# A change to a kernel

A Trainium2 kernel in Tile for eight cores. Each change is traced through the code before it is run; then its result is given, and at the end why.

## The inputs

From the reference program:

~~~python
D_MODEL = 1024
BATCH = 1
SEQ = 1024
DEPTH = 1
CHUNK = 64
Q_BLOCK = 128
HEAD_DIM = 64
MIX_WIDTH = D_MODEL
A_WIDTH = MIX_WIDTH // 2
B_WIDTH = MIX_WIDTH - A_WIDTH
A_HEADS = A_WIDTH // HEAD_DIM
B_HEADS = B_WIDTH // HEAD_DIM
KV_LATENT = 128
IDX_HEADS = 4
IDX_DIM = 32
TOPK_MAX = 256
NUM_BUCKETS = 32
MAX_DISTANCE = 128
ROPE_BASE = 10000.0
RMS_EPS = 1e-6
GN_EPS = 1e-5
FFN_HIDDEN = ((-(-(8 * D_MODEL) // 3) + 255) // 256) * 256
IN_SIZES = [A_WIDTH, KV_LATENT, IDX_HEADS * IDX_DIM, IDX_DIM, IDX_HEADS,
            B_WIDTH, B_WIDTH, B_WIDTH, B_WIDTH]
IN_WIDTH = sum(IN_SIZES)
IN_OFFSETS = [int(o) for o in np.cumsum(IN_SIZES)[:-1]]
kernel_name = "hybrid_dsa_retention_chunk_causal"
_drawn_inputs = setup_float32
def setup_float32(seed: int = 0) -> dict:
    key = jax.random.key(0)
    ks = jax.random.split(key, 20)
    f32 = jnp.float32
    def nrm(k, shape, fan_in):
        return jax.random.normal(k, shape, f32) * fan_in ** -0.5
    def gain(k, shape):
        return 1.0 + 0.02 * jax.random.normal(k, shape, f32)
    return {
        "x": jax.random.normal(ks[0], (BATCH, SEQ, D_MODEL), f32),
        "norm1_w": gain(ks[1], (DEPTH, D_MODEL)),
        "w_in": nrm(ks[2], (DEPTH, D_MODEL, IN_WIDTH), D_MODEL),
        "q_norm_w": gain(ks[3], (DEPTH, HEAD_DIM)),
        "k_norm_w": gain(ks[4], (DEPTH, HEAD_DIM)),
        "kv_norm_w": gain(ks[5], (DEPTH, KV_LATENT)),
        "w_uk": nrm(ks[6], (DEPTH, KV_LATENT, HEAD_DIM), KV_LATENT),
        "w_uv": nrm(ks[7], (DEPTH, KV_LATENT, HEAD_DIM), KV_LATENT),
        "rel_bias": 0.1 * jax.random.normal(ks[8], (NUM_BUCKETS, A_HEADS), f32),
        "ret_gn_w": gain(ks[9], (DEPTH, B_WIDTH)),
        "ret_gn_b": 0.02 * jax.random.normal(ks[10], (DEPTH, B_WIDTH), f32),
        "w_out": nrm(ks[11], (DEPTH, MIX_WIDTH, D_MODEL), MIX_WIDTH),
        "norm2_w": gain(ks[12], (DEPTH, D_MODEL)),
        "w_gate": nrm(ks[13], (DEPTH, D_MODEL, FFN_HIDDEN), D_MODEL),
        "w_up": nrm(ks[14], (DEPTH, D_MODEL, FFN_HIDDEN), D_MODEL),
        "w_down": nrm(ks[15], (DEPTH, FFN_HIDDEN, D_MODEL), FFN_HIDDEN),
    }
def setup_float32(seed=0):
    import zlib
    import numpy as np
    out = dict(_drawn_inputs(seed))
    spreads = {}
    factors = {'q_norm_w': 8.0,
     'k_norm_w': 8.0,
     'kv_norm_w': 8.0,
     'rel_bias': 8.0,
     'ret_gn_w': 31.586,
     'ret_gn_b': 29.857,
     'norm2_w': 13.065}
    for name, (base, spread) in spreads.items():
        noise = np.random.default_rng([zlib.crc32(name.encode()), seed]).standard_normal(out[name].shape)
        drawn = base * np.exp(spread * noise) if base else spread * noise
        out[name] = __import__('jax').numpy.asarray(drawn.astype(out[name].dtype))
    for name, factor in factors.items():
        out[name] = (out[name] * factor).astype(out[name].dtype)
    return out
def setup_inputs():
    return {k: jnp.asarray(v).astype(jnp.bfloat16) for k, v in setup_float32(0).items()}
~~~

## The kernel

This version passes the check below. Parts that the changes do not touch are left out, as marked.

~~~python
import numpy as np
import ml_dtypes
import concourse.bass as bass
import concourse.tile as tile
from concourse import mybir
A = mybir.AluOpType
F = mybir.ActivationFunctionType
AX = mybir.AxisListType
f32 = mybir.dt.float32
bf16 = mybir.dt.bfloat16
RG = [list(range(8))]
EPS = 1e-6
GN_EPS = 1e-5
NEG = -1.0e30
BAD = -1.0e9
RAMP = 0.9e-24
NPASS = 9
NF = 2816
def input_shard_spec():
    return {"x": (None, ("core_a", "core_b", "hbm"), None)}
def _tables():
    p = np.arange(128)
# ... lines 23 to 49 left out
    ident = np.eye(128)
    i = np.arange(128)
    D = np.zeros((128, 8, 128))
    for h in range(8):
        D[:, h] = np.where(i[None] >= p[:, None], np.exp((i[None] - p[:, None]).clip(0) * lg[h]), 0) / 8.0
    QD = np.zeros((128, 4, 128))
    for pr in range(4):
# ... lines 57 to 69 left out
def kernel(tc, ins, outs):
    nc = tc.nc
    V, S, G, T, SP = nc.vector, nc.scalar, nc.gpsimd, nc.tensor, nc.sync
# ... lines 73 to 77 left out
    tb_d = nc.dram_tensor("t_bias", [8, 768], bf16, kind="Internal")
    w_in = ins["w_in"][0].rearrange("(k p) n -> p k n", p=128)
    w_out = ins["w_out"][0].rearrange("(k p) n -> p k n", p=128)
    w_g = ins["w_gate"][0].rearrange("(k p) n -> p k n", p=128)
    w_u = ins["w_up"][0].rearrange("(k p) n -> p k n", p=128)
    w_d = ins["w_down"][0].rearrange("(k p) n -> p k n", p=128)
    def bvec(name, n):
        ap = ins[name]
        return bass.AP(ap.tensor if hasattr(ap, "tensor") else ap, 0, [[0, 128], [1, n]])
    def dep(a, b, sync=True):
        tc.add_manual_dep(
            a.ins, b.ins.name,
            mybir.DependencyInfo(
                mybir.DependencyClass.Sync if sync else mybir.DependencyClass.NoSync,
                mybir.DependencyReason.DATA), reason="order")
    with tc.sbuf_pool(name="wbig", bufs=1) as WP, tc.sbuf_pool(name="per", bufs=1) as P, \
            tc.sbuf_pool(name="wk", bufs=2) as K, tc.psum_pool(name="ps", bufs=1) as PS:
        def pa(name):
            return PS.tile([128, 1024], f32, name=name, tag="A", bufs=2)
        def pb(name, shape, dt=f32):
            return PS.tile(shape, dt, name=name, tag="B", bufs=2)
        def pr_(name, shape, dt=f32):
            return PS.tile(shape, dt, name=name, tag="R", bufs=2)
        NT = [(0, 512), (512, 1024), (1024, 1536), (1536, 2048), (2048, 2560), (2560, 2816)]
        U0 = 45632
        O0 = U0 + 45056
        WIN = WP.tile([128, 8, 2852], bf16, name="WIN", offset=0)
        WOUT = WP.tile([128, 8, 1024], bf16, name="WOUT", offset=O0)
        WU = [WP.tile([128, 8, b - a], bf16, name="WU%d" % i, offset=U0 + i * 8192) for i, (a, b) in enumerate(NT)]
        WG = [WP.tile([128, 8, b - a], bf16, name="WG%d" % i, offset=i * 8192) for i, (a, b) in enumerate(NT)]
        WD = [WP.tile([128, min(4, 22 - 4 * j), 1024], bf16, name="WD%d" % j, offset=(j // 2) * 8192 + (U0 if j % 2 else 0))
              for j in range(6)]
        LB = WP.tile([128, 8, 1024], bf16, name="LB", offset=24576)
        PC = [(0, 512), (512, 768), (768, 1024)]
        EVO = [WP.tile([128, 8, b - a], bf16, name="EVO%d" % i, offset=O0 + a * 16) for i, (a, b) in enumerate(PC)]
        pid_sp = SP.partition_id()
        pid_v = V.partition_id()
        def rsq(out, in0, add, tmp, n=1):
            V.tensor_scalar(out=tmp, in0=in0, scalar1=add, scalar2=None, op0=A.add)
            G.tensor_tensor(out=out, in0=tmp, in1=mh[:, 0:n], op=A.pow)
        last = [None]
        def ld(out, in_, gate=None):
            d = SP.dma_start(out=out, in_=in_)
            if last[0] is not None:
                dep(d, last[0], False)
            if gate is not None:
                dep(d, gate)
            last[0] = d
            return d
        def ldw(src, a, b, gate=None):
            return ld(WIN[:, :, a:b], src[:, :, a:b], gate)
        x = P.tile([128, 1024], bf16, name="x")
        ld(x[:], ins["x"][0])
        cb = P.tile([128, 1792], bf16, name="cb")
        cbi = P.tile([128, 128], bf16, name="cbi")
        S.dma_start(out=cbi[:], in_=cb_d[:, 0:128])
        vec = P.tile([17, 128], bf16, name="vec")
        S.dma_start(out=vec[0:8, :], in_=ins["norm1_w"][0].rearrange("(k p) -> k p", p=128))
        S.dma_start(out=vec[16:17, :], in_=ins["kv_norm_w"][0:1, :])
        mh = P.tile([128, 8], f32, name="mh")
        V.memset(mh[:], -0.5)
        act0 = P.tile([128, 1], f32, name="act0")
        S.activation(out=act0[:], in_=mh[:, 0:1], func=F.Exp)
        ldw(w_in, 512, 804)
        ld(vec[8:16, :], ins["norm2_w"][0].rearrange("(k p) -> k p", p=128))
        wkv = P.tile([128, 128], bf16, name="wkv")
        ld(wkv[:, 0:64], ins["w_uk"][0])
        ld(wkv[:, 64:128], ins["w_uv"][0])
        knw = P.tile([128, 64], bf16, name="knw")
        ld(knw[:], bvec("k_norm_w", 64))
        rb = P.tile([32, 8], bf16, name="rb")
        ld(rb[:], ins["rel_bias"][:, :])
        oh = K.tile([32, 768], bf16, name="oh", tag="zf2")
        ld(oh[:], oh_d[:, :])
        ldw(w_in, 0, 512)
        qnw = P.tile([128, 64], bf16, name="qnw")
        ld(qnw[:], bvec("q_norm_w", 64))
        per = P.tile([128, 144], f32, name="per")
        ld(per[:], per_d[bass.ds(pid_sp * 128, 128), :])
        base = K.tile([128, 1024], f32, name="base", tag="sc")
        ld(base[:], base_d[bass.ds(pid_sp * 128, 128), :])
        ident = cbi[:]
        flip = cb[:, 128:256]
        Dt = cb[:, 256:1280]
        QDt = cb[:, 1280:1792]
        EVIK = P.tile([96, 15, 128], bf16, name="EVIK", tag="evik")
        EVK = P.tile([128, 15, 194], bf16, name="EVK", tag="evk")
        EVU = P.tile([128, 8, 256], bf16, name="EVU", tag="evu")
        wz = K.tile([128, 512], bf16, name="wz", tag="pe")
        V.memset(wz[:], 0.0)
        ones = P.tile([128, 8], bf16, name="ones")
# ... lines 169 to 171 left out
        skv = P.tile([128, 194], bf16, name="skv")
        kaug = P.tile([128, 128], bf16, name="kaug")
        qaug = P.tile([128, 8, 128], bf16, name="qaug")
# ... lines 175 to 180 left out
        junk = K.tile([128, 1024], bf16, name="junk", tag="junk", bufs=1)
        st = P.tile([128, 64], f32, name="st")
        pvec = pr_("pvec", [128, 17], bf16)
        T.transpose(pvec[:], vec[:], ident[0:17, 0:17])
        nv = P.tile([128, 17], f32, name="nv")
        V.tensor_copy(out=nv[:], in_=pvec[:])
# ... lines 187 to 189 left out
        hi = [P.tile([128, 2, 128], bf16, name="hi%d" % k) for k in range(4)]
        lo = [P.tile([128, 2, 128], bf16, name="lo%d" % k) for k in range(4)]
        for k in range(4):
            xtf = K.tile([128, 2, 128], f32, name="xtf", tag="rt%d" % (1 + k % 2))
# ... lines 194 to 196 left out
            V.tensor_tensor(out=lo[k][:], in0=xtf[:], in1=hi[k][:], op=A.subtract)
        S.activation(out=junk[:], in_=x[:], func=F.Square, scale=1.0 / 32, accum_out=st[:, 0:1])
        rstd = st[:, 1:2]
        epsv = st[:, 2:3]
        rsq(rstd, st[:, 0:1], EPS, st[:, 12:13])
        V.tensor_scalar(out=epsv, in0=st[:, 0:1], scalar1=EPS, scalar2=EPS, op0=A.add, op1=A.mult)
        def xs(k, both=True):
            return ([hi[k // 2][:, k % 2, :], lo[k // 2][:, k % 2, :]] if both else [hi[k // 2][:, k % 2, :]])
        def zmm(ps, a, b, both):
            for k in range(8):
                l = xs(k, both)
                for i, src in enumerate(l):
                    m = T.matmul(ps, lhsT=src, rhs=WIN[:, k, a:b], start=(k == 0 and i == 0), stop=(k == 7 and i == len(l) - 1))
                    if k == 0 and i == 0:
                        first = m
            return first
# ... lines 213 to 219 left out
        cth = P.tile([128, 2, 128], bf16, name="cth")
        S.activation(out=cth[:, 0, :], in_=pct[:], func=F.Copy, scale=nv[:, 16:17])
        V.scalar_tensor_tensor(out=cth[:, 1, :], in0=pct[:], scalar=nv[:, 16:17], in1=cth[:, 0, :], op0=A.mult, op1=A.subtract)
        ikaug = P.tile([128, 96], bf16, name="ikaug")
        S.activation(out=ikaug[:, 0:64].rearrange("p (a b) -> p a b", a=2), in_=zi[:, 128:160].unsqueeze(1).to_broadcast([128, 2, 32]),
                     func=F.Copy, scale=rstd)
        V.scalar_tensor_tensor(out=ikaug[:, 64:96], in0=zi[:, 128:160], scalar=rstd, in1=ikaug[:, 0:32], op0=A.mult, op1=A.subtract)
        pik = pr_("pik", [96, 128], bf16)
        T.transpose(pik[:], ikaug[:], ident)
        sik = P.tile([96, 128], bf16, name="sik")
        V.tensor_copy(out=sik[:], in_=pik[:])
# ... lines 231 to 233 left out
        csq = P.tile([128, 128], bf16, name="csq")
        S.activation(out=csq[:], in_=pct[:], func=F.Square, scale=128.0 ** -0.5)
        T.matmul(pkv[:, 128:129], lhsT=csq[:], rhs=ones[:, 0:1], start=True, stop=True)
        V.tensor_scalar(out=st[:, 4:5], in0=pkv[:, 128:129], scalar1=epsv, scalar2=EPS, op0=A.add, op1=A.mult)
        rsq(st[:, 5:6], pkv[:, 128:129], epsv, st[:, 13:14])
        S.activation(out=junk[:, 128:192], in_=pkv[:, 0:64], func=F.Square, scale=0.125, accum_out=st[:, 6:7])
        rsq(st[:, 8:9], st[:, 6:7], st[:, 4:5], st[:, 14:15])
        V.scalar_tensor_tensor(out=kaug[:, 1:65], in0=pkv[:, 0:64], scalar=st[:, 8:9], in1=knw[:], op0=A.mult, op1=A.mult)
        V.scalar_tensor_tensor(out=kaug[:, 65:128], in0=pkv[:, 0:63], scalar=st[:, 8:9], in1=knw[:, 0:63], op0=A.mult, op1=A.mult)
        pkt = pr_("pkt", [128, 128], bf16)
        T.transpose(pkt[:], kaug[:], ident)
        V.tensor_copy(out=skv[:, 0:128], in_=pkt[:])
        S.activation(out=skv[:, 128:192], in_=pkv[:, 64:128], func=F.Copy, scale=st[:, 5:6])
        ziq = P.tile([128, 164], f32, name="ziq")
        S.copy(out=ziq[:], in_=zi[:])
        iqaug = P.tile([128, 4, 96], bf16, name="iqaug")
        iqv = ziq[:, 0:128].rearrange("p (h d) -> p h d", h=4)
        S.copy(out=iqaug[:, :, 0:32], in_=iqv)
        S.copy(out=iqaug[:, :, 64:96], in_=iqv)
        V.tensor_tensor(out=iqaug[:, :, 32:64], in0=iqv, in1=iqaug[:, :, 0:32], op=A.subtract)
# ... lines 254 to 256 left out
        iqT = P.tile([96, 4, 128], bf16, name="iqT", tag="iqT")
        S.copy(out=iqT[:], in_=piq[:])
        iw = ziq[:, 160:164]
        iwp = P.tile([128, 8], f32, name="iwp")
        V.tensor_scalar(out=iwp[:, 0:4], in0=iw, scalar1=0.0, scalar2=None, op0=A.max)
        V.tensor_scalar(out=iwp[:, 4:8], in0=iw, scalar1=0.0, scalar2=None, op0=A.min)
        sT_ = K.tile([8, 768], bf16, name="sT_", tag="zf2")
# ... lines 264 to 278 left out
        BQ = P.tile([128, 8, 256], bf16, name="BQ")
        BK = P.tile([128, 2, 8, 128], bf16, name="BK")
        tbt = tb_d[:, :].tensor
        ld(BQ[:], bass.AP(tbt, 0, [[1, 128], [768, 8], [1, 256]]))
        for s in range(2):
            ld(BK[:, s, :, :], bass.AP(tbt, 384 + 128 - 128 * s, [[1, 128], [768, 8], [1, 128]]))
        ldw(w_in, 804, 1316, trig1)
        ldw(w_in, 2340, 2852, trig1)
        def zcol(a, ps, both=False):
            return zmm(ps, a, a + 512, both)
        zqp = pa("zqp")
        zq = zqp[:, 0:512]
        zcol(0, zq, True)
        sq = K.tile([128, 512], f32, name="sq", tag="zf")
        S.activation(out=sq[:], in_=zq, func=F.Square, scale=0.125)
        qs = P.tile([128, 24], f32, name="qs")
        V.tensor_reduce(out=qs[:, 0:8], in_=sq[:].rearrange("p (h d) -> p h d", h=8), axis=AX.X, op=A.add)
        rsq(qs[:, 16:24], qs[:, 0:8], epsv, qs[:, 8:16], 8)
        qw8 = P.tile([128, 64], f32, name="qw8")
        V.tensor_scalar(out=qw8[:], in0=qnw[:], scalar1=0.125, scalar2=None, op0=A.mult)
        q1 = K.tile([128, 8, 64], f32, name="q1", tag="zf")
        V.tensor_tensor(out=q1[:], in0=zq.rearrange("p (h d) -> p h d", h=8),
                        in1=qs[:, 16:24].unsqueeze(2).to_broadcast([128, 8, 64]), op=A.mult)
        q2 = K.tile([128, 8, 64], f32, name="q2", tag="zf")
        G.tensor_tensor(out=q2[:], in0=q1[:], in1=qw8[:].unsqueeze(1).to_broadcast([128, 8, 64]), op=A.mult)
        S.copy(out=qaug[:, :, 1:65], in_=q2[:])
        G.tensor_tensor(out=qaug[:, :, 65:128], in0=q2[:, :, 0:63], in1=qaug[:, :, 1:64], op=A.subtract)
        qT = [P.tile([128, 2, 128], bf16, name="qT%d" % i, tag="qT%d" % i) for i in range(4)]
        pqt = pb("pqt", [128, 8, 128], bf16)
        for h in range(8):
            T.transpose(pqt[:, h, :], qaug[:, h, :], ident)
        for i in range(4):
            S.copy(out=qT[i][:], in_=pqt[:, 2 * i:2 * i + 2, :])
        ikw = P.tile([96, 8, 128], bf16, name="ikw", tag="ikw")
        V.tensor_copy(out=ikw[:], in_=EVIK[:, bass.ds(pid_v, 8), :])
        ikwf = ikw[:].rearrange("p a b -> p (a b)")
        kw = P.tile([128, 8, 128], bf16, name="kw")
        vw = P.tile([128, 8, 66], bf16, name="vw", tag="vw")
        kwf = kw[:].rearrange("p a b -> p (a b)")
        ss = P.tile([128, 64], f32, name="ss")
        sc = base
        for h in range(4):
# ... lines 321 to 323 left out
            rl = K.tile([128, 1024], f32, name="rl", tag="f4")
# ... lines 325 to 330 left out
            s2t = K.tile([128, 1024], f32, name="s2t", tag="sc")
            V.scalar_tensor_tensor(out=s2t[:], in0=rl[:], scalar=iw[:, h:h + 1], in1=sc[:], op0=A.mult, op1=A.add)
            sc = s2t
        ng, gk, wid, mid = (ss[:, 14 + i:15 + i] for i in range(4))
        invw, nmid, nmid1 = (ss[:, 18 + i:19 + i] for i in range(3))
        u = K.tile([128, 1024], f32, name="u", tag="f4")
        V.tensor_scalar(out=u[:], in0=sc[:], scalar1=gk, scalar2=ng, op0=A.mult, op1=A.max)
        V.reciprocal(out=invw, in_=wid)
        V.scalar_tensor_tensor(out=nmid, in0=mid, scalar=-1.0, in1=invw, op0=A.mult, op1=A.mult)
        V.tensor_scalar(out=nmid1, in0=nmid, scalar1=1.0, scalar2=None, op0=A.add)
        sp = K.tile([128, 1024], f32, name="sp", tag="sc")
        V.scalar_tensor_tensor(out=sp[:], in0=u[:], scalar=0.0, in1=sc[:], op0=A.min, op1=A.add)
        s16 = P.tile([128, 1024], bf16, name="s16", tag="s16")
        V.tensor_scalar(out=s16[:], in0=sp[:], scalar1=invw, scalar2=nmid, op0=A.mult, op1=A.add)
        nsp = K.tile([128, 1024], f32, name="nsp", tag="f4")
        S.activation(out=nsp[:], in_=sp[:], func=F.Identity, scale=invw, bias=nmid1)
        mjunk = P.tile([128, 1024], bf16, name="mjunk", tag="mjunk")
        tt = P.tile([128, 2 * NPASS + 2], f32, name="tt")
        ab = P.tile([128, 2 * NPASS + 2], f32, name="ab")
        pm2 = P.tile([128, 2 * NPASS], f32, name="pm2")
# ... lines 351 to 366 left out
        ms = K.tile([128, 1024], f32, name="ms", tag="sc")
        V.scalar_tensor_tensor(out=ms[:], in0=s16[:], scalar=hi_t, in1=nsp[:], op0=A.is_lt, op1=A.mult)
        pen = ss[:, 24:24 + NPASS]
        V.tensor_scalar(out=pen, in0=cc_, scalar1=0.0, scalar2=-2000.0, op0=A.is_ge, op1=A.mult)
        V.tensor_tensor_reduce(out=ss[:, 36:36 + NPASS], in0=cc_, in1=pen, scale=1.0, scalar=-6.5, op0=A.add, op1=A.max, accum_out=ss[:, 22:23])
        mx8 = P.tile([128, 8], f32, name="mx8")
        V.max(out=mx8[:], in_=ms[:])
        oj = P.tile([128, 8], f32, name="oj")
        V.scalar_tensor_tensor(out=oj[:], in0=per[:, 124:132], scalar=ss[:, 22:23], in1=mx8[:], op0=A.is_equal, op1=A.mult, accum_out=ss[:, 23:24])
        mneg = P.tile([128, 1024], bf16, name="mneg")
        V.tensor_scalar(out=mneg[:], in0=nsp[:], scalar1=ss[:, 23:24], scalar2=NEG, op0=A.is_le, op1=A.mult)
        cos = P.tile([128, 64], f32, name="cos")
        V.tensor_scalar(out=cos[:], in0=per[:, 0:64], scalar1=rstd, scalar2=None, op0=A.mult)
        def rot(zsrc, dst, e):
            zz = zsrc.rearrange("p (h t d) -> p h t d", h=8, t=2)
            dd = dst.rearrange("p (h t d) -> p h t d", h=8, t=2)
            cb_ = cos[:, 0:32].unsqueeze(1).to_broadcast([128, 8, 32])
            sb_ = cos[:, 32:64].unsqueeze(1).to_broadcast([128, 8, 32])
            t1 = K.tile([128, 8, 32], f32, name="t1", tag="rt1")
            t2 = K.tile([128, 8, 32], f32, name="t2", tag="rt2")
            e.tensor_tensor(out=t1[:], in0=zz[:, :, 0, :], in1=cb_, op=A.mult)
            e.tensor_tensor(out=t2[:], in0=zz[:, :, 1, :], in1=sb_, op=A.mult)
            e.tensor_tensor(out=dd[:, :, 0, :], in0=t1[:], in1=t2[:], op=A.subtract)
            t3 = K.tile([128, 8, 32], f32, name="t3", tag="rt1")
            t4 = K.tile([128, 8, 32], f32, name="t4", tag="rt2")
            e.tensor_tensor(out=t3[:], in0=zz[:, :, 0, :], in1=sb_, op=A.mult)
            e.tensor_tensor(out=t4[:], in0=zz[:, :, 1, :], in1=cb_, op=A.mult)
            e.tensor_tensor(out=dd[:, :, 1, :], in0=t3[:], in1=t4[:], op=A.add)
        zkv = pa("zkv")
        dep(zcol(1316, zkv[:, 0:512]), pdl, False)
        zkf = K.tile([128, 512], f32, name="zkf", tag="zk")
        S.copy(out=zkf[:], in_=zkv[:, 0:512])
        zcol(1828, zkv[:, 512:1024])
        vr = P.tile([128, 512], bf16, name="vr", tag="vr")
        S.activation(out=vr[:], in_=zkv[:, 512:1024], func=F.Copy, scale=rstd)
        kr = K.tile([128, 512], f32, name="kr", tag="zk")
        rot(zkf[:], kr[:], G)
        kdec = P.tile([128, 512], bf16, name="kdec", tag="kdec")
        G.tensor_tensor(out=kdec[:].rearrange("p (h d) -> p h d", h=8), in0=kr[:].rearrange("p (h d) -> p h d", h=8),
                        in1=per[:, 100:108].unsqueeze(2).to_broadcast([128, 8, 64]), op=A.mult)
        krb = P.tile([128, 512], bf16, name="krb", tag="krb")
        G.tensor_copy(out=krb[:], in_=kr[:])
        pu = pr_("pu", [128, 4, 128])
        for pr in range(4):
            T.matmul(pu[:, pr, :], lhsT=kdec[:, pr * 128:(pr + 1) * 128], rhs=vr[:, pr * 128:(pr + 1) * 128], start=True, stop=True)
        su = P.tile([128, 4, 64], bf16, name="su")
        S.copy(out=su[0:64], in_=pu[0:64, :, 0:64])
        S.copy(out=su[64:128], in_=pu[64:128, :, 64:128])
# ... lines 415 to 418 left out
        gnw = P.tile([128, 512], bf16, name="gnw", tag="gnw")
        ld(gnw[:], bvec("ret_gn_w", 512), trig1)
        gnb = P.tile([128, 512], bf16, name="gnb", tag="gnb")
        ld(gnb[:], bvec("ret_gn_b", 512), trig1)
        ld(WOUT[:], w_out, trig2)
        for i, (a, b) in enumerate(NT):
            ld(WU[i][:], w_u[:, :, a:b], trig2)
        for i in (0, 1, 2, 5):
            a, b = NT[i]
            ld(WG[i][:], w_g[:, :, a:b])
        V.tensor_copy(out=kw[:], in_=EVK[:, bass.ds(pid_v, 8), 0:128])
        V.tensor_copy(out=vw[:], in_=EVK[:, bass.ds(pid_v, 8), 128:194])
        for h in range(8):
            pl = pa("pl")
            for c in range(2):
                T.matmul(pl[:, c * 512:(c + 1) * 512], lhsT=qT[h // 2][:, h % 2, :], rhs=kwf[:, c * 512:(c + 1) * 512], start=True, stop=(c == 0))
            T.matmul(pl[:, 768:1024], lhsT=flip, rhs=BQ[:, h, :], start=False, stop=True)
            S.copy(out=LB[:, h, :], in_=pl[:])
        ob = P.tile([128, 512], bf16, name="ob", tag="ob")
        zqb = pr_("zqb", [128, 512])
        zcol(804, zqb[:])
        zqbf = K.tile([128, 512], f32, name="zqbf", tag="zk")
        S.copy(out=zqbf[:], in_=zqb[:])
        qrb = P.tile([128, 512], bf16, name="qrb", tag="kdec")
# ... lines 443 to 445 left out
        rh = P.tile([128, 1], f32, name="rh")
        V.tensor_scalar(out=rh[:], in0=rstd, scalar1=0.5, scalar2=None, op0=A.mult)
        th = K.tile([128, 512], f32, name="th", tag="zf2")
        S.activation(out=th[:], in_=zg[:], func=F.Tanh, scale=rh[:])
        zgh = K.tile([128, 512], f32, name="zgh", tag="zf2")
        S.activation(out=zgh[:], in_=zg[:], func=F.Copy, scale=rh[:])
        swu = P.tile([128, 7, 4, 64], bf16, name="swu", tag="evik")
        G.tensor_tensor(out=swu[:], in0=EVU[:, 0:7, :].rearrange("p r (a e) -> p r a e", a=4),
                        in1=per[:, 68:96].rearrange("p (r a) -> p r a", r=7).unsqueeze(3).to_broadcast([128, 7, 4, 64]), op=A.mult)
        ptk = pr_("ptk", [128, 8, 128], bf16)
        for pr in range(4):
            T.transpose(ptk[:, pr, :], krb[:, pr * 128:(pr + 1) * 128], ident)
            T.transpose(ptk[:, 4 + pr, :], qrb[:, pr * 128:(pr + 1) * 128], ident)
        kqT = P.tile([128, 8, 128], bf16, name="kqT", tag="ikw")
        S.copy(out=kqT[:], in_=ptk[:])
        qdT = P.tile([128, 4, 128], bf16, name="qdT", tag="qdT")
        G.tensor_tensor(out=qdT[:], in0=kqT[:, 4:8, :], in1=QDt.rearrange("p (a b) -> p a b", a=4), op=A.mult)
        pst = pr_("pst", [128, 256])
        for r in range(7):
            T.matmul(pst[:], lhsT=ident, rhs=swu[:, r, :, :].rearrange("p a e -> p (a e)"), start=(r == 0), stop=(r == 6))
        stt = P.tile([128, 4, 64], bf16, name="stt")
        S.copy(out=stt[:].rearrange("p a e -> p (a e)"), in_=pst[:])
        ST = P.tile([128, 16, 128], bf16, name="ST", tag="evu")
        sTf, sTr = ST[:, 0:8, :], ST[:, 8:16, :]
        for i in range(2):
            prs = pr_("prs%d" % i, [128, 4, 128])
            for pr in range(4):
                sl = slice(64 * i, 64 * i + 64)
                T.matmul(prs[:, pr, :], lhsT=kqT[sl, pr, :], rhs=kqT[sl, 4 + pr, :], start=True, stop=True)
            S.copy(out=sTf.rearrange("p (a b) c -> p a b c", b=2)[:, :, i, :], in_=prs[:])
        G.tensor_tensor(out=sTr, in0=sTf, in1=Dt.rearrange("p (a c) -> p a c", c=128), op=A.mult)
        ys = P.tile([128, 8, 64], f32, name="ys", tag="evk")
        for i in range(2):
            pys = pr_("py%d" % i, [128, 4, 64])
            sl = slice(64 * i, 64 * i + 64)
            for pr in range(4):
                h = 2 * pr + i
                T.matmul(pys[:, pr, :], lhsT=sTr[:, h, :], rhs=vr[:, h * 64:(h + 1) * 64], start=True, stop=False)
                T.matmul(pys[:, pr, :], lhsT=qdT[sl, pr, :], rhs=stt[sl, pr, :], start=False, stop=True)
            S.copy(out=ys[:].rearrange("p (a b) e -> p a b e", b=2)[:, :, i, :], in_=pys[:])
        oa = P.tile([128, 512], bf16, name="oa")
        nmx = P.tile([128, 8], bf16, name="nmx")
        po = None
        for h in range(8):
            lj = K.tile([128, 1024], bf16, name="lj", tag="junk", bufs=1)
            lttr = V.tensor_tensor_reduce(out=lj[:], in0=LB[:, h, :], in1=mneg[:], scale=1.0, scalar=-3.0e38, op0=A.add, op1=A.max, accum_out=st[:, 48 + h:49 + h])
            if h % 2 == 0:
                continue
            V.tensor_scalar(out=nmx[:, h - 1:h + 1], in0=st[:, 47 + h:49 + h], scalar1=-1.0, scalar2=None, op0=A.mult)
            pm = pb("pm", [1, 2, 128])
            for i in range(2):
                T.matmul(pm[:, i, :], lhsT=nmx[:, h - 1 + i:h + i], rhs=ident, start=True, stop=True)
            S.copy(out=qT[h // 2][0:1, :, :], in_=pm[:])
        for h in range(8):
            pp = pa("pp")
            for s in range(8):
                ps = pp[:, s * 128:(s + 1) * 128]
                T.matmul(ps, lhsT=mneg[:, s * 128:(s + 1) * 128], rhs=ident, start=True, stop=False)
                if s >= 6:
                    T.matmul(ps, lhsT=flip, rhs=BK[:, s - 6, h, :], start=False, stop=False)
                T.matmul(ps, lhsT=kw[:, s, :], rhs=qT[h // 2][:, h % 2, :], start=False, stop=True)
            pe = K.tile([128, 8, 128], bf16, name="pe", tag="pe")
# ... lines 508 to 510 left out
            for s in range(8):
                T.matmul(po[:, h % 4, :], lhsT=pe[:, s, :], rhs=vw[:, s, 0:65], start=(s == 0), stop=(s == 7))
            if h % 4 == 3:
                rc = K.tile([128, 4], f32, name="rc", tag="rc")
# ... lines 515 to 517 left out
        gs = P.tile([128, 40], f32, name="gs")
        sg = K.tile([128, 512], f32, name="sg", tag="zk")
        G.tensor_tensor(out=sg[:], in0=th[:], in1=zgh[:], op=A.mult)
        sg2 = K.tile([128, 512], f32, name="sg2", tag="zk")
# ... lines 522 to 525 left out
        yc = K.tile([128, 8, 64], f32, name="yc", tag="zf")
        G.tensor_tensor(out=yc[:], in0=ys[:], in1=gs[:, 8:16].unsqueeze(2).to_broadcast([128, 8, 64]), op=A.subtract)
        ysq = K.tile([128, 8, 64], f32, name="ysq", tag="zf")
# ... lines 529 to 531 left out
        sgw = K.tile([128, 512], f32, name="sgw", tag="zf2")
        G.tensor_tensor(out=sgw[:], in0=sg2[:], in1=gnw[:], op=A.mult)
        sgb = K.tile([128, 512], f32, name="sgb", tag="zf2")
        G.tensor_tensor(out=sgb[:], in0=sg2[:], in1=gnb[:], op=A.mult)
        y2 = K.tile([128, 8, 64], f32, name="y2", tag="zf")
# ... lines 537 to 540 left out
        for i in (3, 4):
            a, b = NT[i]
            ld(WG[i][:], w_g[:, :, a:b])
        oT = [P.tile([128, 4, 128], bf16, name="oT%d" % c, tag="oT%d" % c) for c in range(2)]
# ... lines 545 to 557 left out
        x2 = K.tile([128, 1024], f32, name="x2", tag="sc")
        x2b = P.tile([128, 1024], bf16, name="x2b", tag="s16")
        hT = [P.tile([128, 4, 128], bf16, name="hT%d" % c, tag=("gnb", "vw")[c]) for c in range(2)]
        for c in range(2):
# ... lines 562 to 566 left out
            V.tensor_tensor(out=hT[c][:], in0=px2[:], in1=nv[:, 8 + 4 * c:12 + 4 * c].unsqueeze(2).to_broadcast([128, 4, 128]), op=A.mult)
        junk2 = K.tile([128, 1024], bf16, name="junk2", tag="junk", bufs=1)
# ... lines 569 to 571 left out
        for c in range(2):
            sl = slice(c * 512, (c + 1) * 512)
            V.tensor_tensor(out=x2[:, sl], in0=px[c][:, 0:512], in1=x[:, sl], op=A.add)
        aT = [P.tile([128, 4, 128], bf16, name="aT%d" % i, tag=("krb", "kdec", "vr", "qdT", "iqT", "gnw")[i]) for i in range(6)]
        for i, (a, b) in enumerate(NT):
            n = b - a
            pg = pb("pg", [128, 512])
            pup = pr_("pup", [128, 512])
            for k in range(8):
                T.matmul(pg[:, 0:n], lhsT=hT[k // 4][:, k % 4, :], rhs=WG[i][:, k, :], start=(k == 0), stop=(k == 7))
            for k in range(8):
                T.matmul(pup[:, 0:n], lhsT=hT[k // 4][:, k % 4, :], rhs=WU[i][:, k, :], start=(k == 0), stop=(k == 7))
            sl_ = K.tile([128, 512], f32, name="sl_", tag="zf")
            S.activation(out=sl_[:, 0:n], in_=pg[:, 0:n], func=F.Silu, scale=rstd2)
            ac = K.tile([128, 512], bf16, name="ac", tag="pe")
            V.scalar_tensor_tensor(out=ac[:, 0:n], in0=pup[:, 0:n], scalar=rstd2, in1=sl_[:, 0:n], op0=A.mult, op1=A.mult)
            pat = PS.tile([128, 4, 128], bf16, name="pat", tag="A", bufs=2)
            for j in range(n // 128):
                T.transpose(pat[:, j, :], ac[:, j * 128:(j + 1) * 128], ident)
            S.copy(out=aT[i][:, 0:n // 128, :], in_=pat[:, 0:n // 128, :])
# ... lines 592 to 595 left out
        fin = [P.tile([128, b - a], bf16, name="fin%d" % i, tag=("ob", "qT0", "qT1")[i]) for i, (a, b) in enumerate(PC)]
        pf = pa("pf")
        for i, (a, b) in enumerate(PC):
            for k in range(22):
                T.matmul(pf[:, a:b], lhsT=aT[k // 4][:, k % 4, :], rhs=WD[k // 4][:, k % 4, a:b], start=(k == 0), stop=(k == 21))
            V.tensor_tensor(out=fin[i][:], in0=pf[:, a:b], in1=x2[:, a:b], op=A.add)
# ... lines 602 to 609 left out
~~~

## The check

Each version is built for the chip and then run in the instruction-level simulator with its race detector on. The run must end, and the outputs must be finite and agree with the reference within bounds. A version can fail by a data race, a semaphore race, a deadlock, NaN or inf, wrong values, a read of memory that it has not written, or a refusal by the build. The simulator fills memory that was never written with NaN and refuses most reads of bytes that still belong to an earlier tile. Tile gives a tile its slot at its first write; tiles of one tag take their slots in the order in which the code first writes them, while other ready work may be reordered; a deadlock over slots is found when the kernel is built.

## Change 1, to the kernel above

~~~diff
--- before.py
+++ after.py
@@ -107,7 +107,7 @@
         WG = [WP.tile([128, 8, b - a], bf16, name="WG%d" % i, offset=i * 8192) for i, (a, b) in enumerate(NT)]
         WD = [WP.tile([128, min(4, 22 - 4 * j), 1024], bf16, name="WD%d" % j, offset=(j // 2) * 8192 + (U0 if j % 2 else 0))
               for j in range(6)]
-        LB = WP.tile([128, 8, 1024], bf16, name="LB", offset=24576)
+        LB = WP.tile([128, 8, 1024], bf16, name="LB", offset=U0 + 24576)
         PC = [(0, 512), (512, 768), (768, 1024)]
         EVO = [WP.tile([128, 8, b - a], bf16, name="EVO%d" % i, offset=O0 + a * 16) for i, (a, b) in enumerate(PC)]
         pid_sp = SP.partition_id()
@@ -132,14 +132,14 @@
         cbi = P.tile([128, 128], bf16, name="cbi")
         S.dma_start(out=cbi[:], in_=cb_d[:, 0:128])
         vec = P.tile([17, 128], bf16, name="vec")
-        S.dma_start(out=vec[0:8, :], in_=ins["norm1_w"][0].rearrange("(k p) -> k p", p=128))
+        ld(vec[0:8, :], ins["norm1_w"][0].rearrange("(k p) -> k p", p=128))
+        S.dma_start(out=vec[8:16, :], in_=ins["norm2_w"][0].rearrange("(k p) -> k p", p=128))
         S.dma_start(out=vec[16:17, :], in_=ins["kv_norm_w"][0:1, :])
         mh = P.tile([128, 8], f32, name="mh")
         V.memset(mh[:], -0.5)
         act0 = P.tile([128, 1], f32, name="act0")
         S.activation(out=act0[:], in_=mh[:, 0:1], func=F.Exp)
         ldw(w_in, 512, 804)
-        ld(vec[8:16, :], ins["norm2_w"][0].rearrange("(k p) -> k p", p=128))
         wkv = P.tile([128, 128], bf16, name="wkv")
         ld(wkv[:, 0:64], ins["w_uk"][0])
         ld(wkv[:, 64:128], ins["w_uv"][0])
@@ -165,7 +165,7 @@
         EVU = P.tile([128, 8, 256], bf16, name="EVU", tag="evu")
         wz = K.tile([128, 512], bf16, name="wz", tag="pe")
         V.memset(wz[:], 0.0)
-        ones = P.tile([128, 8], bf16, name="ones")
+        ones = P.tile([128, 128], bf16, name="ones")
         V.memset(ones[:], 1.0)
         G.memset(EVIK[:, 0:7, :], 0.0)
         G.memset(EVK[:, 0:7, :], 0.0)
@@ -194,7 +194,7 @@
             V.tensor_tensor(out=xtf[:], in0=pxt[k // 2][:, 2 * (k % 2):2 * (k % 2) + 2, :],
                             in1=nv[:, 2 * k:2 * k + 2].unsqueeze(2).to_broadcast([128, 2, 128]), op=A.mult)
             S.copy(out=hi[k][:], in_=xtf[:])
-            V.tensor_tensor(out=lo[k][:], in0=xtf[:], in1=hi[k][:], op=A.subtract)
+            (G if k % 2 else V).tensor_tensor(out=lo[k][:], in0=xtf[:], in1=hi[k][:], op=A.subtract)
         S.activation(out=junk[:], in_=x[:], func=F.Square, scale=1.0 / 32, accum_out=st[:, 0:1])
         rstd = st[:, 1:2]
         epsv = st[:, 2:3]
@@ -277,11 +277,7 @@
         ldw(w_in, 1828, 2340, trig1)
         ld(cb[:], cb_d[:, :], trig1)
         BQ = P.tile([128, 8, 256], bf16, name="BQ")
-        BK = P.tile([128, 2, 8, 128], bf16, name="BK")
-        tbt = tb_d[:, :].tensor
-        ld(BQ[:], bass.AP(tbt, 0, [[1, 128], [768, 8], [1, 256]]))
-        for s in range(2):
-            ld(BK[:, s, :, :], bass.AP(tbt, 384 + 128 - 128 * s, [[1, 128], [768, 8], [1, 128]]))
+        ld(BQ[:], bass.AP(tb_d[:, :].tensor, 0, [[1, 128], [768, 8], [1, 256]]))
         ldw(w_in, 804, 1316, trig1)
         ldw(w_in, 2340, 2852, trig1)
         def zcol(a, ps, both=False):
@@ -289,26 +285,12 @@
         zqp = pa("zqp")
         zq = zqp[:, 0:512]
         zcol(0, zq, True)
-        sq = K.tile([128, 512], f32, name="sq", tag="zf")
-        S.activation(out=sq[:], in_=zq, func=F.Square, scale=0.125)
+        zqf = K.tile([128, 512], f32, name="zqf", tag="zf")
+        S.copy(out=zqf[:], in_=zq)
+        sq = K.tile([128, 512], f32, name="sq", tag="zf2")
+        S.activation(out=sq[:], in_=zqf[:], func=F.Square, scale=0.125)
         qs = P.tile([128, 24], f32, name="qs")
         V.tensor_reduce(out=qs[:, 0:8], in_=sq[:].rearrange("p (h d) -> p h d", h=8), axis=AX.X, op=A.add)
-        rsq(qs[:, 16:24], qs[:, 0:8], epsv, qs[:, 8:16], 8)
-        qw8 = P.tile([128, 64], f32, name="qw8")
-        V.tensor_scalar(out=qw8[:], in0=qnw[:], scalar1=0.125, scalar2=None, op0=A.mult)
-        q1 = K.tile([128, 8, 64], f32, name="q1", tag="zf")
-        V.tensor_tensor(out=q1[:], in0=zq.rearrange("p (h d) -> p h d", h=8),
-                        in1=qs[:, 16:24].unsqueeze(2).to_broadcast([128, 8, 64]), op=A.mult)
-        q2 = K.tile([128, 8, 64], f32, name="q2", tag="zf")
-        G.tensor_tensor(out=q2[:], in0=q1[:], in1=qw8[:].unsqueeze(1).to_broadcast([128, 8, 64]), op=A.mult)
-        S.copy(out=qaug[:, :, 1:65], in_=q2[:])
-        G.tensor_tensor(out=qaug[:, :, 65:128], in0=q2[:, :, 0:63], in1=qaug[:, :, 1:64], op=A.subtract)
-        qT = [P.tile([128, 2, 128], bf16, name="qT%d" % i, tag="qT%d" % i) for i in range(4)]
-        pqt = pb("pqt", [128, 8, 128], bf16)
-        for h in range(8):
-            T.transpose(pqt[:, h, :], qaug[:, h, :], ident)
-        for i in range(4):
-            S.copy(out=qT[i][:], in_=pqt[:, 2 * i:2 * i + 2, :])
         ikw = P.tile([96, 8, 128], bf16, name="ikw", tag="ikw")
         V.tensor_copy(out=ikw[:], in_=EVIK[:, bass.ds(pid_v, 8), :])
         ikwf = ikw[:].rearrange("p a b -> p (a b)")
@@ -331,6 +313,24 @@
             s2t = K.tile([128, 1024], f32, name="s2t", tag="sc")
             V.scalar_tensor_tensor(out=s2t[:], in0=rl[:], scalar=iw[:, h:h + 1], in1=sc[:], op0=A.mult, op1=A.add)
             sc = s2t
+        rsq(qs[:, 16:24], qs[:, 0:8], epsv, qs[:, 8:16], 8)
+        qw8 = P.tile([128, 64], f32, name="qw8")
+        V.tensor_scalar(out=qw8[:], in0=qnw[:], scalar1=0.125, scalar2=None, op0=A.mult)
+        q1 = K.tile([128, 8, 64], f32, name="q1", tag="zf")
+        G.tensor_tensor(out=q1[:], in0=zqf[:].rearrange("p (h d) -> p h d", h=8),
+                        in1=qs[:, 16:24].unsqueeze(2).to_broadcast([128, 8, 64]), op=A.mult)
+        q2 = K.tile([128, 8, 64], f32, name="q2", tag="zf")
+        G.tensor_tensor(out=q2[:], in0=q1[:], in1=qw8[:].unsqueeze(1).to_broadcast([128, 8, 64]), op=A.mult)
+        S.copy(out=qaug[:, :, 1:65], in_=q2[:])
+        G.tensor_tensor(out=qaug[:, :, 65:128], in0=q2[:, :, 0:63], in1=qaug[:, :, 1:64], op=A.subtract)
+        qT = [P.tile([128, 128], bf16, name="qT%d" % i, tag="qT%d" % i) for i in range(8)]
+        pqt = pb("pqt", [128, 8, 128], bf16)
+        for h in range(8):
+            tq = T.transpose(pqt[:, h, :], qaug[:, h, :], ident)
+            if h == 0:
+                dep(tq, pdl, False)
+        for i in range(8):
+            S.copy(out=qT[i][:], in_=pqt[:, i, :])
         ng, gk, wid, mid = (ss[:, 14 + i:15 + i] for i in range(4))
         invw, nmid, nmid1 = (ss[:, 18 + i:19 + i] for i in range(3))
         u = K.tile([128, 1024], f32, name="u", tag="f4")
@@ -375,6 +375,14 @@
         V.scalar_tensor_tensor(out=oj[:], in0=per[:, 124:132], scalar=ss[:, 22:23], in1=mx8[:], op0=A.is_equal, op1=A.mult, accum_out=ss[:, 23:24])
         mneg = P.tile([128, 1024], bf16, name="mneg")
         V.tensor_scalar(out=mneg[:], in0=nsp[:], scalar1=ss[:, 23:24], scalar2=NEG, op0=A.is_le, op1=A.mult)
+        V.tensor_copy(out=kw[:], in_=EVK[:, bass.ds(pid_v, 8), 0:128])
+        V.tensor_copy(out=vw[:], in_=EVK[:, bass.ds(pid_v, 8), 128:194])
+        for h in range(8):
+            pl = pa("pl")
+            for c in range(2):
+                T.matmul(pl[:, c * 512:(c + 1) * 512], lhsT=qT[h][:], rhs=kwf[:, c * 512:(c + 1) * 512], start=True, stop=(c == 0))
+            T.matmul(pl[:, 768:1024], lhsT=flip, rhs=BQ[:, h, :], start=False, stop=True)
+            S.copy(out=LB[:, h, :], in_=pl[:])
         cos = P.tile([128, 64], f32, name="cos")
         V.tensor_scalar(out=cos[:], in0=per[:, 0:64], scalar1=rstd, scalar2=None, op0=A.mult)
         def rot(zsrc, dst, e):
@@ -420,20 +428,10 @@
         ld(gnw[:], bvec("ret_gn_w", 512), trig1)
         gnb = P.tile([128, 512], bf16, name="gnb", tag="gnb")
         ld(gnb[:], bvec("ret_gn_b", 512), trig1)
-        ld(WOUT[:], w_out, trig2)
-        for i, (a, b) in enumerate(NT):
-            ld(WU[i][:], w_u[:, :, a:b], trig2)
-        for i in (0, 1, 2, 5):
+        ld(WOUT[:], w_out)
+        for t, i in (("u", 0), ("g", 0), ("u", 1), ("g", 1), ("u", 2), ("g", 2), ("g", 3), ("g", 4), ("g", 5), ("u", 5)):
             a, b = NT[i]
-            ld(WG[i][:], w_g[:, :, a:b])
-        V.tensor_copy(out=kw[:], in_=EVK[:, bass.ds(pid_v, 8), 0:128])
-        V.tensor_copy(out=vw[:], in_=EVK[:, bass.ds(pid_v, 8), 128:194])
-        for h in range(8):
-            pl = pa("pl")
-            for c in range(2):
-                T.matmul(pl[:, c * 512:(c + 1) * 512], lhsT=qT[h // 2][:, h % 2, :], rhs=kwf[:, c * 512:(c + 1) * 512], start=True, stop=(c == 0))
-            T.matmul(pl[:, 768:1024], lhsT=flip, rhs=BQ[:, h, :], start=False, stop=True)
-            S.copy(out=LB[:, h, :], in_=pl[:])
+            ld((WU if t == "u" else WG)[i][:], (w_u if t == "u" else w_g)[:, :, a:b], trig2)
         ob = P.tile([128, 512], bf16, name="ob", tag="ob")
         zqb = pr_("zqb", [128, 512])
         zcol(804, zqb[:])
@@ -452,64 +450,74 @@
         swu = P.tile([128, 7, 4, 64], bf16, name="swu", tag="evik")
         G.tensor_tensor(out=swu[:], in0=EVU[:, 0:7, :].rearrange("p r (a e) -> p r a e", a=4),
                         in1=per[:, 68:96].rearrange("p (r a) -> p r a", r=7).unsqueeze(3).to_broadcast([128, 7, 4, 64]), op=A.mult)
-        ptk = pr_("ptk", [128, 8, 128], bf16)
-        for pr in range(4):
-            T.transpose(ptk[:, pr, :], krb[:, pr * 128:(pr + 1) * 128], ident)
-            T.transpose(ptk[:, 4 + pr, :], qrb[:, pr * 128:(pr + 1) * 128], ident)
-        kqT = P.tile([128, 8, 128], bf16, name="kqT", tag="ikw")
-        S.copy(out=kqT[:], in_=ptk[:])
-        qdT = P.tile([128, 4, 128], bf16, name="qdT", tag="qdT")
-        G.tensor_tensor(out=qdT[:], in0=kqT[:, 4:8, :], in1=QDt.rearrange("p (a b) -> p a b", a=4), op=A.mult)
-        pst = pr_("pst", [128, 256])
-        for r in range(7):
-            T.matmul(pst[:], lhsT=ident, rhs=swu[:, r, :, :].rearrange("p a e -> p (a e)"), start=(r == 0), stop=(r == 6))
-        stt = P.tile([128, 4, 64], bf16, name="stt")
-        S.copy(out=stt[:].rearrange("p a e -> p (a e)"), in_=pst[:])
-        ST = P.tile([128, 16, 128], bf16, name="ST", tag="evu")
-        sTf, sTr = ST[:, 0:8, :], ST[:, 8:16, :]
-        for i in range(2):
-            prs = pr_("prs%d" % i, [128, 4, 128])
-            for pr in range(4):
-                sl = slice(64 * i, 64 * i + 64)
-                T.matmul(prs[:, pr, :], lhsT=kqT[sl, pr, :], rhs=kqT[sl, 4 + pr, :], start=True, stop=True)
-            S.copy(out=sTf.rearrange("p (a b) c -> p a b c", b=2)[:, :, i, :], in_=prs[:])
-        G.tensor_tensor(out=sTr, in0=sTf, in1=Dt.rearrange("p (a c) -> p a c", c=128), op=A.mult)
-        ys = P.tile([128, 8, 64], f32, name="ys", tag="evk")
-        for i in range(2):
-            pys = pr_("py%d" % i, [128, 4, 64])
-            sl = slice(64 * i, 64 * i + 64)
-            for pr in range(4):
-                h = 2 * pr + i
-                T.matmul(pys[:, pr, :], lhsT=sTr[:, h, :], rhs=vr[:, h * 64:(h + 1) * 64], start=True, stop=False)
-                T.matmul(pys[:, pr, :], lhsT=qdT[sl, pr, :], rhs=stt[sl, pr, :], start=False, stop=True)
-            S.copy(out=ys[:].rearrange("p (a b) e -> p a b e", b=2)[:, :, i, :], in_=pys[:])
         oa = P.tile([128, 512], bf16, name="oa")
         nmx = P.tile([128, 8], bf16, name="nmx")
         po = None
         for h in range(8):
             lj = K.tile([128, 1024], bf16, name="lj", tag="junk", bufs=1)
             lttr = V.tensor_tensor_reduce(out=lj[:], in0=LB[:, h, :], in1=mneg[:], scale=1.0, scalar=-3.0e38, op0=A.add, op1=A.max, accum_out=st[:, 48 + h:49 + h])
-            if h % 2 == 0:
+            if h in (2, 4, 6):
                 continue
-            V.tensor_scalar(out=nmx[:, h - 1:h + 1], in0=st[:, 47 + h:49 + h], scalar1=-1.0, scalar2=None, op0=A.mult)
+            h0 = h if h < 2 else h - 1
+            n = h + 1 - h0
+            V.tensor_scalar(out=nmx[:, h0:h + 1], in0=st[:, 48 + h0:49 + h], scalar1=-1.0, scalar2=None, op0=A.mult)
             pm = pb("pm", [1, 2, 128])
-            for i in range(2):
-                T.matmul(pm[:, i, :], lhsT=nmx[:, h - 1 + i:h + i], rhs=ident, start=True, stop=True)
-            S.copy(out=qT[h // 2][0:1, :, :], in_=pm[:])
+            for i in range(n):
+                T.matmul(pm[:, i, :], lhsT=nmx[:, h0 + i:h0 + i + 1], rhs=ident, start=True, stop=True)
+            for i in range(n):
+                S.copy(out=qT[h0 + i][0:1, :], in_=pm[:, i, :])
         for h in range(8):
             pp = pa("pp")
             for s in range(8):
                 ps = pp[:, s * 128:(s + 1) * 128]
                 T.matmul(ps, lhsT=mneg[:, s * 128:(s + 1) * 128], rhs=ident, start=True, stop=False)
                 if s >= 6:
-                    T.matmul(ps, lhsT=flip, rhs=BK[:, s - 6, h, :], start=False, stop=False)
-                T.matmul(ps, lhsT=kw[:, s, :], rhs=qT[h // 2][:, h % 2, :], start=False, stop=True)
+                    T.matmul(ps, lhsT=BQ[:, h, (s - 6) * 128:(s - 5) * 128], rhs=flip, start=False, stop=False)
+                T.matmul(ps, lhsT=kw[:, s, :], rhs=qT[h][:], start=False, stop=True)
             pe = K.tile([128, 8, 128], bf16, name="pe", tag="pe")
             S.activation(out=pe[:].rearrange("p a b -> p (a b)"), in_=pp[:], func=F.Exp)
             if h % 4 == 0:
                 po = pb("po", [128, 4, 65])
             for s in range(8):
-                T.matmul(po[:, h % 4, :], lhsT=pe[:, s, :], rhs=vw[:, s, 0:65], start=(s == 0), stop=(s == 7))
+                pvl = T.matmul(po[:, h % 4, :], lhsT=pe[:, s, :], rhs=vw[:, s, 0:65], start=(s == 0), stop=(s == 7))
+            if h == 1:
+                ptk = pr_("ptk", [128, 8, 128], bf16)
+                for pr in range(4):
+                    m = T.transpose(ptk[:, pr, :], krb[:, pr * 128:(pr + 1) * 128], ident)
+                    dep(m, pvl, False)
+                    T.transpose(ptk[:, 4 + pr, :], qrb[:, pr * 128:(pr + 1) * 128], ident)
+                kqT = P.tile([128, 8, 128], bf16, name="kqT", tag="ikw")
+                S.copy(out=kqT[:], in_=ptk[:])
+                qdT = P.tile([128, 4, 128], bf16, name="qdT", tag="qdT")
+                G.tensor_tensor(out=qdT[:], in0=kqT[:, 4:8, :], in1=QDt.rearrange("p (a b) -> p a b", a=4), op=A.mult)
+            if h == 2:
+                pst = pr_("pst", [128, 256])
+                for r in range(7):
+                    m = T.matmul(pst[:], lhsT=ident, rhs=swu[:, r, :, :].rearrange("p a e -> p (a e)"), start=(r == 0), stop=(r == 6))
+                    dep(m, pvl, False)
+                stt = P.tile([128, 4, 64], bf16, name="stt")
+                S.copy(out=stt[:].rearrange("p a e -> p (a e)"), in_=pst[:])
+                ST = P.tile([128, 16, 128], bf16, name="ST", tag="evu")
+                sTf, sTr = ST[:, 0:8, :], ST[:, 8:16, :]
+                for i in range(2):
+                    prs = pr_("prs%d" % i, [128, 4, 128])
+                    for pr in range(4):
+                        sl = slice(64 * i, 64 * i + 64)
+                        m = T.matmul(prs[:, pr, :], lhsT=kqT[sl, pr, :], rhs=kqT[sl, 4 + pr, :], start=True, stop=True)
+                        dep(m, pvl, False)
+                    S.copy(out=sTf.rearrange("p (a b) c -> p a b c", b=2)[:, :, i, :], in_=prs[:])
+                G.tensor_tensor(out=sTr, in0=sTf, in1=Dt.rearrange("p (a c) -> p a c", c=128), op=A.mult)
+            if h == 4:
+                ys = P.tile([128, 8, 64], f32, name="ys", tag="evk")
+                for i in range(2):
+                    pys = pr_("py%d" % i, [128, 4, 64])
+                    sl = slice(64 * i, 64 * i + 64)
+                    for pr in range(4):
+                        hh = 2 * pr + i
+                        m = T.matmul(pys[:, pr, :], lhsT=sTr[:, hh, :], rhs=vr[:, hh * 64:(hh + 1) * 64], start=True, stop=False)
+                        dep(m, pvl, False)
+                        T.matmul(pys[:, pr, :], lhsT=qdT[sl, pr, :], rhs=stt[sl, pr, :], start=False, stop=True)
+                    S.copy(out=ys[:].rearrange("p (a b) e -> p a b e", b=2)[:, :, i, :], in_=pys[:])
             if h % 4 == 3:
                 rc = K.tile([128, 4], f32, name="rc", tag="rc")
                 V.reciprocal(out=rc[:], in_=po[:, :, 64])
@@ -540,7 +548,7 @@
         G.tensor_tensor(out=ob[:], in0=y2f, in1=sgb[:], op=A.add)
         for i in (3, 4):
             a, b = NT[i]
-            ld(WG[i][:], w_g[:, :, a:b])
+            ld(WU[i][:], w_u[:, :, a:b])
         oT = [P.tile([128, 4, 128], bf16, name="oT%d" % c, tag="oT%d" % c) for c in range(2)]
         pot = pr_("pot", [128, 4, 128], bf16)
         for k in range(4):
@@ -564,41 +572,52 @@
             px2 = pr_("px2", [128, 4, 128], bf16)
             for k in range(4):
                 T.transpose(px2[:, k, :], x2b[:, (4 * c + k) * 128:(4 * c + k + 1) * 128], ident)
-            V.tensor_tensor(out=hT[c][:], in0=px2[:], in1=nv[:, 8 + 4 * c:12 + 4 * c].unsqueeze(2).to_broadcast([128, 4, 128]), op=A.mult)
+            hTl = V.tensor_tensor(out=hT[c][:], in0=px2[:], in1=nv[:, 8 + 4 * c:12 + 4 * c].unsqueeze(2).to_broadcast([128, 4, 128]), op=A.mult)
         junk2 = K.tile([128, 1024], bf16, name="junk2", tag="junk", bufs=1)
         S.activation(out=junk2[:], in_=x2b[:], func=F.Square, scale=1.0 / 32, accum_out=st[:, 9:10])
         rstd2 = st[:, 11:12]
         rsq(rstd2, st[:, 9:10], EPS, st[:, 15:16])
         for c in range(2):
             sl = slice(c * 512, (c + 1) * 512)
-            V.tensor_tensor(out=x2[:, sl], in0=px[c][:, 0:512], in1=x[:, sl], op=A.add)
+            m = V.tensor_tensor(out=x2[:, sl], in0=px[c][:, 0:512], in1=x[:, sl], op=A.add)
+            dep(m, hTl, False)
         aT = [P.tile([128, 4, 128], bf16, name="aT%d" % i, tag=("krb", "kdec", "vr", "qdT", "iqT", "gnw")[i]) for i in range(6)]
         for i, (a, b) in enumerate(NT):
             n = b - a
-            pg = pb("pg", [128, 512])
-            pup = pr_("pup", [128, 512])
-            for k in range(8):
-                T.matmul(pg[:, 0:n], lhsT=hT[k // 4][:, k % 4, :], rhs=WG[i][:, k, :], start=(k == 0), stop=(k == 7))
-            for k in range(8):
-                T.matmul(pup[:, 0:n], lhsT=hT[k // 4][:, k % 4, :], rhs=WU[i][:, k, :], start=(k == 0), stop=(k == 7))
-            sl_ = K.tile([128, 512], f32, name="sl_", tag="zf")
-            S.activation(out=sl_[:, 0:n], in_=pg[:, 0:n], func=F.Silu, scale=rstd2)
-            ac = K.tile([128, 512], bf16, name="ac", tag="pe")
-            V.scalar_tensor_tensor(out=ac[:, 0:n], in0=pup[:, 0:n], scalar=rstd2, in1=sl_[:, 0:n], op0=A.mult, op1=A.mult)
-            pat = PS.tile([128, 4, 128], bf16, name="pat", tag="A", bufs=2)
-            for j in range(n // 128):
-                T.transpose(pat[:, j, :], ac[:, j * 128:(j + 1) * 128], ident)
-            S.copy(out=aT[i][:, 0:n // 128, :], in_=pat[:, 0:n // 128, :])
+            nb = n // 128
+            pg = pb("pg", [128, 4, 128])
+            pup = pr_("pup", [128, 4, 128])
+            for ps, w in ((pg, WG), (pup, WU)):
+                for j in range(nb):
+                    for k in range(8):
+                        T.matmul(ps[:, j, :], lhsT=w[i][:, k, j * 128:(j + 1) * 128], rhs=hT[k // 4][:, k % 4, :], start=(k == 0), stop=(k == 7))
+            if i == 0:
+                dg = K.tile([128, 2, 128], bf16, name="dg", tag="rt1")
+                V.tensor_scalar(out=dg[:, 0, :], in0=ident, scalar1=rstd2, scalar2=None, op0=A.mult)
+                V.scalar_tensor_tensor(out=dg[:, 1, :], in0=ident, scalar=rstd2, in1=dg[:, 0, :], op0=A.mult, op1=A.subtract)
+                pR = PS.tile([128, 128], f32, name="pR", tag="A", bufs=2)
+                for j in range(2):
+                    T.matmul(pR[:], lhsT=ones[:], rhs=dg[:, j, :], start=(j == 0), stop=(j == 1))
+                R = P.tile([128, 128], f32, name="R")
+                V.tensor_copy(out=R[:], in_=pR[:])
+            Rb = R[:].unsqueeze(1).to_broadcast([128, nb, 128])
+            g1 = K.tile([128, 4, 128], f32, name="g1", tag="zf")
+            V.tensor_tensor(out=g1[:, 0:nb, :], in0=pg[:, 0:nb, :], in1=Rb, op=A.mult)
+            sl_ = K.tile([128, 4, 128], f32, name="sl_", tag="zf2")
+            S.activation(out=sl_[:, 0:nb, :], in_=g1[:, 0:nb, :], func=F.Silu)
+            slr = K.tile([128, 4, 128], f32, name="slr", tag="zk")
+            G.tensor_tensor(out=slr[:, 0:nb, :], in0=sl_[:, 0:nb, :], in1=Rb, op=A.mult)
+            V.tensor_tensor(out=aT[i][:, 0:nb, :], in0=pup[:, 0:nb, :], in1=slr[:, 0:nb, :], op=A.mult)
         for j in range(6):
             a = 4 * j
             b = min(22, a + 4)
             ld(WD[j][:], w_d[:, a:b, :])
-        fin = [P.tile([128, b - a], bf16, name="fin%d" % i, tag=("ob", "qT0", "qT1")[i]) for i, (a, b) in enumerate(PC)]
-        pf = pa("pf")
+        fin = [P.tile([128, b - a], bf16, name="fin%d" % i, tag=("ob", "fin1", "fin2")[i]) for i, (a, b) in enumerate(PC)]
+        pf = [PS.tile([128, b - a], f32, name="pf%d" % i, tag=("A", "A", "B")[i], bufs=2) for i, (a, b) in enumerate(PC)]
         for i, (a, b) in enumerate(PC):
             for k in range(22):
-                T.matmul(pf[:, a:b], lhsT=aT[k // 4][:, k % 4, :], rhs=WD[k // 4][:, k % 4, a:b], start=(k == 0), stop=(k == 21))
-            V.tensor_tensor(out=fin[i][:], in0=pf[:, a:b], in1=x2[:, a:b], op=A.add)
+                T.matmul(pf[i][:], lhsT=aT[k // 4][:, k % 4, :], rhs=WD[k // 4][:, k % 4, a:b], start=(k == 0), stop=(k == 21))
+            V.tensor_tensor(out=fin[i][:], in0=pf[i][:], in1=x2[:, a:b], op=A.add)
         ov = outs[0][0].rearrange("(r p) f -> p r f", p=128)
         with tc.collective(replica_groups=RG, shared_outs=[e[:] for e in EVO], sems=len(PC)) as cc:
             for i, (a, b) in enumerate(PC):
~~~

### Trace

1. Hunks in order:
   - `LB` moves to offset `U0 + 24576`.
   - `vec` rows 0:8 move to `ld`, and rows 8:16 move to the S queue.
   - `ones` grows to 128 columns.
   - `lo[1]` and `lo[3]` are computed on G.
   - `BK` and its two loads go; `BQ` serves both uses.
   - `zqf` (tag zf) holds `zq`; `sq` moves to zf2; the q1/q2/qT code moves after the score loop; `qT` becomes eight [128,128] tiles.
   - `kw`, `vw` and the `pl` loop move before `cos` and `zkv`.
   - The weight loads are reordered: WU3 and WU4 become the late pair, and WOUT loses its gate.
   - The retention matmuls move inside the `pp` loop; heads 0 and 1 get their own `pm`.
   - The `x2` adds get an order edge behind `hTl`.
   - The FFN is computed transposed, with a row-broadcast `R`; `pat` and `ac` go.
   - `fin` gets new tags; `pf` becomes three tiles.

2. LB bytes. U0 = 45632, so LB is 70208 to 86592 (8·1024·2 = 16384 bytes). WIN is 8·2852·2 = 45632 bytes and ends at U0. WU2 ends at U0+24576 = 70208, exactly where LB starts. WU3 and WU4 cover 70208 to 86592. WU5 starts at U0+40960 = 86592, just after LB, and ends at 90688 = O0. Are WU3 or WU4 loaded before LB is finished with? The early list is u0,g0,u1,g1,u2,g2,g3,g4,g5,u5, so neither is in it. `ld(WU[i][:], w_u[:, :, a:b])` for (3, 4) stands after the `lttr` reads, so their slots come from LB's release. All twelve WU and WG tiles are loaded once.

3. Can the SP chain block on itself? WG0 needs WIN released, and the last WIN reads (`zcol(804, …)` and `zg`) are written after these loads. They run on T and need only `hi`/`lo`, earlier WIN loads and PSUM; no later SP load feeds them. WU3 and WU4 wait for `lttr`, which needs LB and `mneg`. WD0, WD2 and WD4 reuse WG0 to WG2; WD1, WD3 and WD5 reuse WU0 to WU2, all after the FFN reads. No cycle is visible.

4. `vec`. Rows 0:8, 8:16 and 16:17 are each written by one DMA before `T.transpose(pvec[:], vec[:], …)`. Tile generates the waits for both queues. All 17 rows are covered.

5. `lo` on G: `xtf`, `hi` and `lo` are all SBUF, so the rule that GpSimd cannot touch PSUM is kept. `ones` is memset over `ones[:]`, all 128 columns; the printed reader uses `ones[:, 0:1]`.

6. Does `BQ` give the same bias as `BK`? BQ[p,h,j] = tb[h,p+j]. With `flip` antidiagonal, new out[m,n] = BQ[127−n, h, 128c+m] = tb[127−n+128c+m], key m on partitions and query n on columns. The LB matmul gives out[q,j] = tb[127−q+j], the same value for j = 128c+m. Old: `BK` gave tb[639−128c−m+n]. The two indices add to 766 for c=0 (639+127) and c=1 (511+255), so the old load was a mirrored half of the table. The filling of the table is left out; the new form agrees with the bias already used for the row maximum. Slices 0:128 and 128:256 are in range.

7. The q path. Tag zf, two slots: zqf takes one, q1 the other, q2 waits for zqf, whose last reader is the q1 product. Tag zf2: oh, sT_, then sq after oh's release. q1 moves to G with `zqf` and `qs` in SBUF. `pqt` is 8·128·2 = 2048 bytes, one bank. `qT[i]` takes `pqt[:, i, :]`, i = 0, 4, 7 alike. `dep(tq, pdl, False)` needs `pdl` bound by then; its definition is left out, perhaps in the score loop just above.

8. Tag A order is now zqp, the score tiles, pl×8, zkv, later pp, rather than zkv before pl. Could pl need something that only follows zkv? It reads `qT`, `kw`, `flip` and `BQ`. `kw` comes from EVK, whose source `skv` is finished early; zkv feeds `su` and EVU. The collective lines are left out, and no printed line makes EVK depend on `su`. `kw` and `vw` are still written before their readers. LB's region has no earlier owner, so pl's evacuation no longer waits on WIN.

9. Row 0 of `qT`. h=0: h0=0, n=1, `st[:, 48:49]`. h=1: h0=1, n=1, `st[:, 49:50]`. h=3: h0=2, n=2, `st[:, 50:52]` into `nmx[:, 2:4]`. h=7: h0=6, `st[:, 54:56]`. Every head is covered once. With n=1, `pm[:, 1, :]` is neither written nor read. The copies into `qT[h0 + i][0:1, :]` follow the pl reads of that tile, and Tile tracks that WAR.

10. Retention inside the `pp` loop. Tag R order stays ptk, pst, prs0, prs1, py0, py1, pot. kqT is made at h=1, used at h=2; ST and stt at h=2, used at h=4. `hh` replaces `h`, so the later `h % 4` test keeps its value; without that rename it would have been spoiled. `ys` takes EVK's slot after `kw` and `vw` are copied; ST takes EVU's after `swu`. `pvl` and `m` are both on T, so NoSync edges only order one queue. `ptk` orders its first transposes, and they do not touch `po`'s bank. No wait is lost.

11. Transposed FFN. out[f, token] = Σ w[:,k,f]·hT[k], K = M = N = 128. Four column groups share a bank: does group j+1's start hurt group j? The Trainium skill's page on PSUM says `first_mm` clears bits over the whole bank, not data, so sequential groups are safe but interleaved ones lose sums. hT[1] may arrive after hT[0], so group 1's k=0 could look ready before group 0's k=4. Tile's bank tracking gives two TensorE instructions on one bank of one tensor their queue order, so group 0 ends first.

12. `R`: ones^T·dg gives R[m,n] = Σp dg[p,n] = rstd2[n], in two bf16 parts summed in fp32. Then g1 = pg·R, sl_ = silu(g1), slr = sl_·R, aT = pup·slr, which is up·rstd2·silu(gate·rstd2). Each V product has one PSUM input; the G product has none. aT[f, block, token] is the layout `pat` produced, and the last piece writes blocks 0 and 1, matching k = 20, 21.

13. Does pR wait for ever on tag A? The `px` tiles, if in tag A, free after the x2 adds, which need `px`, `x` and `hTl`; hTl needs px2 in tag R. Nothing there needs pR. pf0 and pf1 follow in A, pf2 (1 KiB) in B after pg's releases. Slots of 2, 1 and 1 banks doubled still make eight.

14. Space: BK frees 4096 bytes per partition; `ones` adds 240, `R` 512, fin1 and fin2 1024. dg is 512 bytes in a 1024-byte rt1 slot. The total shrinks.

15. WOUT without its gate: 90688 to 107072 has no earlier owner, and EVO still takes those bytes after WOUT's reads.

16. Weighing: no fault was followed to a failure. The riskiest new access is LB beside WU3 and WU4, closed by the late `for i in (3, 4)` loads; next are the shared-bank FFN groups, closed by TensorE queue order. What remains are the unseen `pdl` and collective lines. The forecast is a pass.

Verdict before the run: it passes the check (chance of passing: 82 in 100).

### Result

The version passed the check.

## Why change 1 passed

A near version read memory that it had not written, or went out of bounds:

~~~text
concourse.bass_interp.WorkerFailure: Worker process crashed during simulation: 3 (exit code 1), 4 (exit code 1), 7 (exit code 1)
Worker 3 raised RuntimeError: Attempt to read data for psum tensor po_864 (id: 46) accessed memory that's potentially conflicting with
- pxt1_194 (line 98, id: 4)
- piq_299 (line 98, id: 10)
- pm_681 (line 98, id: 35)
[len(s
~~~

From that version to this one:

~~~diff
--- before.py
+++ after.py
@@ -514,6 +514,6 @@
                     sl = slice(64 * i, 64 * i + 64)
                     for pr in range(4):
-                        h = 2 * pr + i
-                        m = T.matmul(pys[:, pr, :], lhsT=sTr[:, h, :], rhs=vr[:, h * 64:(h + 1) * 64], start=True, stop=False)
+                        hh = 2 * pr + i
+                        m = T.matmul(pys[:, pr, :], lhsT=sTr[:, hh, :], rhs=vr[:, hh * 64:(hh + 1) * 64], start=True, stop=False)
                         dep(m, pvl, False)
                         T.matmul(pys[:, pr, :], lhsT=qdT[sl, pr, :], rhs=stt[sl, pr, :], start=False, stop=True)
~~~

The place most easily broken is the loop variable. Retention code now sits inside `for h in range(8):`, ahead of `if h % 4 == 3:`. The old block assigned `h = 2 * pr + i` in a loop of its own; the moved block writes `hh = 2 * pr + i`, so `h` still names the attention head.

The near version kept the old name. In the trip for head 4, `if h % 4 == 0:` takes a new `po`, and the `pvl` matmuls write only `po[:, 0, :]`. The retention loop then ends with pr = 3, i = 1, which leaves `h` at 7. 7 % 4 == 3, so `V.reciprocal(out=rc[:], in_=po[:, :, 64])` runs when blocks 1, 2 and 3 are unwritten.

The message fits: a read of `po_864` reaches bytes of `pxt1`, `piq` and `pm`; `pm` and `po` share tag B. The part of the message shown does not name the reading instruction; in the code the reciprocal is the first read of `po`. With `hh`, the test is true only at heads 3 and 7, when all four blocks are written. The deciding rule is Python scoping in the code, and the message shows the checker refusing a read of `po` bytes that still belong to earlier tiles.

On a chip. No chip run of this version is shown, and a pass in the simulator leaves that open.

The trace in hindsight. Step 10 decided it: "`hh` replaces `h`, so the later `h % 4` test keeps its value; without that rename it would have been spoiled", which is exactly the near version's fault. Step 5's "the printed reader uses `ones[:, 0:1]`" leaves out a second printed reader, `lhsT=ones[:]` in the `pR` matmul; the memset covers that one too, and step 12 uses it. Step 16 nevertheless ranked LB beside WU3 and WU4 as riskiest and did not mention the variable. Steps 7, 8 and 13 rested on left-out lines (`pdl`, the score tiles and collective, the tag of `px`), and step 6 on the unprinted table and `flip`. The pass settles that `pdl` is bound, that the new tag order does not deadlock, and that the `BQ` bias stays within the check's bounds.

To carry over. When a block with its own inner loops is moved into an unrolled Python loop, check every name it assigns against the names the outer body still tests afterwards; a reused index can make a branch read PSUM blocks not yet written.
